# A change to a kernel

A Trainium2 kernel in Tile for eight cores. Each change is traced through the code before it is run; then its result is given, and at the end why.

## The reference

~~~python
import math
import jax, jax.numpy as jnp
from jax import lax
import numpy as np
D_MODEL = 1024
BATCH = 1
SEQ = 2048
DEPTH = 1
MIX_WIDTH = D_MODEL
SB_WIDTH = D_MODEL // 2
SB_HEADS = 8
SB_HEAD_DIM = SB_WIDTH // SB_HEADS
POOL_WIDTH = MIX_WIDTH - SB_WIDTH
POOL_WINDOWS = (2, 4, 8, 16)
POOL_GROUPS = len(POOL_WINDOWS)
POOL_GROUP_DIM = POOL_WIDTH // POOL_GROUPS
IN_WIDTH = 3 * SB_WIDTH + POOL_WIDTH
D_FF = -(-8 * D_MODEL // (3 * 256)) * 256
Q_BLOCK = 128
N_MOD = 6
EPS = 1e-6
kernel_name = "hybrid_stickbreak_pool_block"
def rmsnorm(x, g):
    xf = x.astype(jnp.float32)
    y = xf * lax.rsqrt(jnp.mean(xf * xf, axis=-1, keepdims=True) + EPS)
    return (y * g.astype(jnp.float32)).astype(x.dtype)
def stick_breaking_attention(q, k, v):
    S = q.shape[2]
    inv_sqrt = 1.0 / math.sqrt(q.shape[-1])
    outs = []
    for i in range(S // Q_BLOCK):
        L = (i + 1) * Q_BLOCK
        qb = q[:, :, i * Q_BLOCK:L].astype(jnp.float32)
        kb = k[:, :, :L].astype(jnp.float32)
        vb = v[:, :, :L].astype(jnp.float32)
        z = jnp.einsum('bhqd,bhkd->bhqk', qb, kb) * inv_sqrt
        t_idx = i * Q_BLOCK + jnp.arange(Q_BLOCK)[:, None]
        s_idx = jnp.arange(L)[None, :]
        mask = s_idx < t_idx
        log1m = jnp.where(mask, -jax.nn.softplus(z), 0.0)
        after = lax.cumsum(log1m, axis=3, reverse=True) - log1m
        logw = jax.nn.log_sigmoid(z) + after
        w = jnp.where(mask, jnp.exp(jnp.where(mask, logw, 0.0)), 0.0)
        outs.append(jnp.einsum('bhqk,bhkd->bhqd', w, vb))
    return jnp.concatenate(outs, axis=2).astype(v.dtype)
def pooling_mixer(u, w_pool, pool_scale):
    B, S, P = u.shape
    uf = u.astype(jnp.float32)
    cs = jnp.concatenate([jnp.zeros((B, 1, P), jnp.float32), jnp.cumsum(uf, axis=1)], axis=1)
    t = jnp.arange(S)
    parts = []
    for g, win in enumerate(POOL_WINDOWS):
        sl = slice(g * POOL_GROUP_DIM, (g + 1) * POOL_GROUP_DIM)
        lo = jnp.maximum(t + 1 - win, 0)
        cnt = (t + 1 - lo).astype(jnp.float32)
        csg = cs[..., sl]
        mean = (csg[:, 1:] - csg[:, lo]) / cnt[None, :, None]
        parts.append(mean - uf[..., sl])
    pooled = jnp.stack(parts, axis=2)
    y = jnp.einsum('bsgc,gcd->bsgd', pooled, w_pool.astype(jnp.float32)).reshape(B, S, P)
    return (y * pool_scale.astype(jnp.float32)).astype(u.dtype)
def setup_float32(seed: int = 0) -> dict:
    key = jax.random.key(0)
    ks = jax.random.split(key, 16)
    f32 = jnp.float32
    def nrm(k, shape, fan_in):
        return jax.random.normal(k, shape, f32) * fan_in ** -0.5
    def gain(k):
        return 1.0 + 0.05 * jax.random.normal(k, (DEPTH, D_MODEL), f32)
    return {
        "x": jax.random.normal(ks[0], (BATCH, SEQ, D_MODEL), f32),
        "c": jax.random.normal(ks[1], (BATCH, D_MODEL), f32),
        "w_cond": nrm(ks[2], (DEPTH, D_MODEL, N_MOD * D_MODEL), D_MODEL),
        "b_cond": 0.01 * jax.random.normal(ks[3], (DEPTH, N_MOD * D_MODEL), f32),
        "g_mix_pre": gain(ks[4]),
        "g_mix_post": gain(ks[5]),
        "w_in": nrm(ks[6], (DEPTH, D_MODEL, IN_WIDTH), D_MODEL),
        "w_pool": nrm(ks[7], (DEPTH, POOL_GROUPS, POOL_GROUP_DIM, POOL_GROUP_DIM), POOL_GROUP_DIM),
        "pool_scale": 1.0 + 0.1 * jax.random.normal(ks[8], (DEPTH, POOL_WIDTH), f32),
        "w_out": nrm(ks[9], (DEPTH, MIX_WIDTH, D_MODEL), MIX_WIDTH),
        "g_ffn_pre": gain(ks[10]),
        "g_ffn_post": gain(ks[11]),
        "w_gate": nrm(ks[12], (DEPTH, D_MODEL, D_FF), D_MODEL),
        "w_up": nrm(ks[13], (DEPTH, D_MODEL, D_FF), D_MODEL),
        "w_down": nrm(ks[14], (DEPTH, D_FF, D_MODEL), D_FF),
    }
def reference_float32(x, c, w_cond, b_cond, g_mix_pre, g_mix_post, w_in, w_pool, pool_scale,
              w_out, g_ffn_pre, g_ffn_post, w_gate, w_up, w_down):
    B, S, D = x.shape
    for l in range(DEPTH):
        mod = jax.nn.silu(c) @ w_cond[l] + b_cond[l]
        shift_m, scale_m, gate_m, shift_f, scale_f, gate_f = [
            m[:, None, :] for m in jnp.split(mod, N_MOD, axis=-1)]
        h = rmsnorm(x, g_mix_pre[l]) * (1.0 + scale_m) + shift_m
        proj = h @ w_in[l]
        q, k, v, u = jnp.split(proj, [SB_WIDTH, 2 * SB_WIDTH, 3 * SB_WIDTH], axis=-1)
        to_heads = lambda a: a.reshape(B, S, SB_HEADS, SB_HEAD_DIM).transpose(0, 2, 1, 3)
        attn = stick_breaking_attention(to_heads(q), to_heads(k), to_heads(v))
        attn = attn.transpose(0, 2, 1, 3).reshape(B, S, SB_WIDTH)
        pool = pooling_mixer(u, w_pool[l], pool_scale[l])
        mix = jnp.concatenate([attn, pool], axis=-1) @ w_out[l]
        x = x + gate_m * rmsnorm(mix, g_mix_post[l])
        h = rmsnorm(x, g_ffn_pre[l]) * (1.0 + scale_f) + shift_f
        f = (jax.nn.silu(h @ w_gate[l]) * (h @ w_up[l])) @ w_down[l]
        x = x + gate_f * rmsnorm(f, g_ffn_post[l])
    return x
_drawn_inputs = setup_float32
def setup_float32(seed=0):
    import zlib
    import numpy as np
    out = dict(_drawn_inputs(seed))
    spreads = {}
    factors = {'b_cond': 3.724}
    for name, (base, spread) in spreads.items():
        noise = np.random.default_rng([zlib.crc32(name.encode()), seed]).standard_normal(out[name].shape)
        drawn = base * np.exp(spread * noise) if base else spread * noise
        out[name] = __import__('jax').numpy.asarray(drawn.astype(out[name].dtype))
    for name, factor in factors.items():
        out[name] = (out[name] * factor).astype(out[name].dtype)
    return out
def setup_inputs():
    return {k: jnp.asarray(v).astype(jnp.bfloat16) for k, v in setup_float32(0).items()}
def reference(**inputs):
    out = reference_float32(**{k: v.astype(jnp.float32) for k, v in inputs.items()})
    return jax.tree.map(lambda v: v.astype(jnp.bfloat16), out)
~~~

## The kernel

This version passes the check below. Lines that stand in the diff are not repeated here, as marked.

~~~python
import numpy as np
import ml_dtypes
from concourse import mybir
import concourse.bass as bass
from concourse.masks import make_identity
A = mybir.AluOpType
F = mybir.ActivationFunctionType
AX = mybir.AxisListType
BF = mybir.dt.bfloat16
F32 = mybir.dt.float32
EPS = 1e-6
WINS = (2, 4, 8, 16)
NFF = 22
NKT = 8
def input_shard_spec():
    eight = ("core_a", "core_b", "hbm")
    return {"w_cond": (None, eight, None), "c": (None, eight)}
def _bands():
    main = np.zeros((8, 2, 128, 4, 128), np.float32)
    halo = np.zeros((8, 3, 128, 4, 128), np.float32)
    j = np.arange(128)
    for r in range(8):
        for c in range(2):
            t = c * 1024 + r * 128 + j
            for g, win in enumerate(WINS):
                cnt = np.minimum(t + 1, win).astype(np.float32)
                for i in range(128):
                    main[r, c, i, g] = np.where((i <= j) & (i > j - win), 1.0 / cnt, 0.0) - (i == j)
                for p in range(16):
                    row = np.where(p - 16 > j - win, 1.0 / cnt, 0.0)
                    if r > 0:
                        halo[r, c, (r - 1) * 16 + p, g] = row
                    elif c == 1:
                        halo[r, 2, 7 * 16 + p, g] = row
# ... lines 35 to 50 stand in the diff
            n = cc.remote_dma_broadcast_einops(dst, src, remote_sem=cc.sems[0], rearrange="R p S f -> S p R f")
            cc.wait_inc(cc.sems[0], n, acquire=[dst])
    with tc.sbuf_pool(name="sb", bufs=1) as sb, tc.psum_pool(name="ps", bufs=1) as ps:
        def pd():
            return ps.tile([128, 1024], F32, name="d", bufs=1)
# ... lines 56 to 64 stand in the diff
        win_t = regA[:, 0:16384].rearrange("p (k f) -> p k f", k=8)
        wc_t = regA[:, 16384:22528]
        wup = regA[:].rearrange("p (k f) -> p k f", k=8)
        wgate_t = sb.tile([128, 22528], BF, name="wgate")
        wgate = wgate_t[:].rearrange("p (k f) -> p k f", k=8)
        wout = sb.tile([128, 8, 1024], BF, name="wout")
        wpool = sb.tile([128, 4, 128], BF, name="wpool")
        xs = sb.tile([128, 2, 1024], BF, name="xs")
        band = sb.tile([128, 5, 4, 128], BF, name="band")
        ident = sb.tile([128, 128], BF, name="ident")
        onesb = sb.tile([128, 128], BF, name="onesb")
        onesf = sb.tile([128, 1], F32, name="onesf")
        nhalf = sb.tile([128, 1], F32, name="nhalf")
        maskb = sb.tile([128, 128], BF, name="maskb")
# ... lines 79 to 141 stand in the diff
                    nc.scalar.activation(hT[:, k], tp[:, k * 128:(k + 1) * 128], F.Identity, bias=sh[:, k:k + 1], scale=a[:, k:k + 1])
# ... lines 143 to 252 stand in the diff
                nc.tensor.matmul(pp[:, gs], lhsT=us[:, c, gs], rhs=band[:, c, g], start=True, stop=False, skip_group_check=True)
                if c == 0:
                    nc.tensor.matmul(pp[:, gs], lhsT=hal[:, 0, gs], rhs=band[:, 2, g], start=False, stop=True, skip_group_check=True)
                else:
                    nc.tensor.matmul(pp[:, gs], lhsT=hal[:, 1, gs], rhs=band[:, 3, g], start=False, stop=False, skip_group_check=True)
# ... lines 258 to 263 stand in the diff
                nc.tensor.matmul(py[:, gs], lhsT=wpool[:, g], rhs=pl[:, gs], start=True, stop=True, skip_group_check=True)
# ... lines 265 to 292 stand in the diff
                for k in range(8):
                    for q in range(4):
                        W = wgate if q < 2 else wup
# ... lines 296 to 329 stand in the diff
~~~

## The check

Each version is built for the chip and then run in the instruction-level simulator with its race detector on. The run must end, and the outputs must be finite and agree with the reference within bounds. A version can fail by a data race, a semaphore race, a deadlock, NaN or inf, wrong values, a read of memory that it has not written, or a refusal by the build. The simulator fills memory that was never written with NaN and refuses most reads of bytes that still belong to an earlier tile. Tile gives a tile its slot at its first write; tiles of one tag take their slots in the order in which the code first writes them, while other ready work may be reordered; a deadlock over slots is found when the kernel is built.

## Change 1, to the kernel above

~~~diff
--- before.py
+++ after.py
@@ -35,16 +35,20 @@
     t = np.concatenate([main, halo], axis=1).transpose(0, 2, 1, 3, 4).reshape(1024, 5 * 512)
     return np.ascontiguousarray(t.astype(ml_dtypes.bfloat16))
 def kernel(tc, ins, outs):
+    with tc.manual_schedule(engines={mybir.EngineType.PE, mybir.EngineType.Activation, mybir.EngineType.DVE, mybir.EngineType.Pool, mybir.EngineType.SP}):
+        _body(tc, ins, outs)
+def _body(tc, ins, outs):
     nc = tc.nc
     G = [list(range(8))]
     out = outs[0]
     x = ins["x"]
     w_in = ins["w_in"]
-    pid = nc.sync.partition_id()
     bands_d = nc.inline_tensor(_bands(), name="bands")
-    def ag(dst, src, pat):
+    def ag(dst, src, pat, between=None):
         with tc.collective(replica_groups=G, shared_outs=[dst], sems=1) as cc:
             n = cc.remote_dma_broadcast_einops(dst, src, remote_sem=cc.sems[0], repeat=pat)
+            if between is not None:
+                between()
             cc.wait_inc(cc.sems[0], n, acquire=[dst])
     def a2a(dst, src):
         with tc.collective(replica_groups=G, shared_outs=[dst], sems=1) as cc:
@@ -56,9 +60,9 @@
         def pg():
             return ps.tile([128, 512], F32, name="g", bufs=2)
         def pz():
-            return ps.tile([128, 512], F32, name="z", tag="z", bufs=3)
+            return ps.tile([128, 512], F32, name="z", bufs=2)
         def pt():
-            return ps.tile([128, 1024], BF, name="t", tag="z", bufs=3)
+            return ps.tile([128, 1024], BF, name="t", bufs=1)
         def pa():
             return ps.tile([128, 512], F32, name="av", bufs=1)
         regA = sb.tile([128, 22528], BF, name="regA")
@@ -79,63 +83,53 @@
         ccol = sb.tile([128, 1], BF, name="ccol")
         vrow = sb.tile([128, 128], BF, name="vrow")
         vcol = sb.tile([128, 128], F32, name="vcol")
-        nc.scalar.dma_start(out=ccol[:], in_=ins["c"][0, :].rearrange("(p o) -> p o", o=1))
-        nc.gpsimd.memset(vrow[:], 0.0)
+        rcv = [sb.tile([128, 8, 192], BF, name=f"rcv{c}") for c in range(2)]
+        kk = sb.tile([128, 2048], BF, name="kk")
+        us = sb.tile([128, 2, 512], BF, name="us")
+        hal = sb.tile([128, 2, 512], BF, name="hal")
+        scr = sb.tile([128, 1024], F32, name="scr")
+        mods = sb.tile([128, 48], F32, name="mods")
+        acol = sb.tile([128, 2, 8], F32, name="acol")
+        sc = sb.tile([128, 1], BF, name="sc")
+        sg0 = sb.tile([128, 1], F32, name="sg0")
+        nc.vector.memset(nhalf[:], -0.5)
+        nc.scalar.activation(sg0[:], nhalf[:], F.Sigmoid)
+        nc.vector.memset(onesb[:], 1.0)
+        nc.vector.memset(onesf[:], 1.0)
+        nc.vector.memset(vrow[:], 0.0)
+        make_identity(nc, ident[:])
+        nc.sync.dma_start(out=ccol[:], in_=ins["c"][0, :].rearrange("(p o) -> p o", o=1))
+        nc.sync.dma_start(out=wc_t[:, 0:1024], in_=ins["w_cond"][0, :, 0:1024])
+        nc.sync.dma_start(out=wc_t[:, 1024:2048], in_=ins["w_cond"][0, :, 1024:2048])
+        pid = nc.sync.partition_id()
+        nc.sync.dma_start(out=xs[:, 0], in_=x[0, bass.ds(pid * 128, 128), :])
         nc.scalar.dma_start(out=vrow[0:48, :], in_=ins["b_cond"][0, :].rearrange("(r f) -> r f", f=128))
         for i, n in enumerate(("g_mix_pre", "g_mix_post", "g_ffn_pre", "g_ffn_post")):
             nc.scalar.dma_start(out=vrow[48 + 8 * i:56 + 8 * i, :], in_=ins[n][0, :].rearrange("(r f) -> r f", f=128))
         nc.scalar.dma_start(out=vrow[80:84, :], in_=ins["pool_scale"][0, :].rearrange("(r f) -> r f", f=128))
-        nc.sync.dma_start(out=wc_t[:, 0:2048], in_=ins["w_cond"][0, :, 0:2048])
-        for c in range(2):
-            nc.sync.dma_start(out=xs[:, c], in_=x[0, bass.ds(pid * 128 + c * 1024, 128), :])
-        for k in range(8):
-            stg = sb.tile([128, 1024], BF, name="stg", bufs=2)
-            nc.sync.dma_start(out=stg[:], in_=w_in[0, k * 128:(k + 1) * 128, 0:1024])
-            nc.sync.dma_start(out=win_t[:, k, 1024:1536], in_=w_in[0, k * 128:(k + 1) * 128, 1024:1536])
-            nc.vector.tensor_copy(win_t[:, k, 0:1024].rearrange("p (h g f) -> p g h f", h=8, g=2), stg[:].rearrange("p (g h f) -> p g h f", g=2, h=8))
-        nc.sync.dma_start(out=win_t[:, :, 1536:2048], in_=w_in[0, :, 1536:2048].rearrange("(k p) f -> p k f", p=128))
-        nc.sync.dma_start(out=wc_t[:, 2048:6144], in_=ins["w_cond"][0, :, 2048:6144])
-        nc.sync.dma_start(out=band[:].rearrange("p a g f -> p (a g f)"), in_=bands_d[bass.ds(pid * 128, 128), :])
-        nc.sync.dma_start(out=wpool[:], in_=ins["w_pool"][0].rearrange("g k d -> k g d"))
-        nc.sync.dma_start(out=wout[:], in_=ins["w_out"][0].rearrange("(k p) f -> p k f", p=128))
-        make_identity(nc, ident[:])
-        nc.vector.memset(onesb[:], 1.0)
-        nc.vector.memset(onesf[:], 1.0)
-        nc.vector.memset(nhalf[:], -0.5)
-        nc.gpsimd.memset(maskb[:], 0.0)
-        nc.gpsimd.affine_select(maskb[:], maskb[:], [[-1, 128]], A.is_gt, -1e30, base=0, channel_multiplier=1)
-        def rstd_of(ms, name):
-            t = sb.tile([128, 1], F32, name=name, bufs=2)
-            nc.vector.tensor_scalar(t[:], ms, 1.0 / 1024, EPS, A.mult, A.add)
-            r = sb.tile([128, 1], F32, name=name + "r", bufs=2)
+        def load_win(k):
+            nc.sync.dma_start(out=win_t[:, k, 0:1536], in_=w_in[0, k * 128:(k + 1) * 128, 0:1536])
+        load_win(0)
+        load_win(1)
+        def ms_tile():
+            return sb.tile([128, 1], F32, name="ms", bufs=4)
+        def rstd_a(ms):
+            t = sb.tile([128, 1], F32, name="rt", bufs=2)
+            if len(ms) == 1:
+                nc.vector.tensor_scalar(t[:], ms[0], EPS, None, A.add)
+            else:
+                nc.vector.tensor_scalar(t[:], ms[0], ms[1], EPS, A.add, A.add)
+            return t
+        def rstd_b(t):
+            r = sb.tile([128, 1], F32, name="rr", bufs=2)
             nc.gpsimd.tensor_tensor(r[:], t[:], nhalf[:], A.pow)
             return r
-        sc = sb.tile([128, 1], BF, name="sc")
-        sg0 = sb.tile([128, 1], F32, name="sg0")
-        nc.scalar.activation(sg0[:], ccol[:], F.Sigmoid)
-        nc.vector.tensor_tensor(sc[:], ccol[:], sg0[:], A.mult)
-        vt = pt()
-        nc.tensor.transpose(vt[:, 0:128], vrow[:], ident[:])
-        nc.vector.tensor_copy(vcol[:], vt[:, 0:128])
-        mods = sb.tile([128, 48], F32, name="mods")
-        def mod_part(lo, hi, nm):
-            n = hi - lo
-            pm = pa()
-            for j in range(lo, hi):
-                nc.tensor.matmul(pm[:, j - lo:j - lo + 1], lhsT=wc_t[:, j * 128:(j + 1) * 128], rhs=sc[:], start=True, stop=True)
-            ms = sb.tile([128, n], F32, name=nm + "s")
-            nc.vector.tensor_copy(ms[:], pm[:, 0:n])
-            mg = sb.tile([128, 8, n], F32, name=nm + "g")
-            ag(mg[:], ms[:], "R p f -> S p R f")
-            nc.vector.tensor_reduce(mods[:, lo:hi], mg[:].rearrange("p r f -> p f r"), AX.X, A.add)
-            nc.vector.tensor_tensor(mods[:, lo:hi], mods[:, lo:hi], vcol[:, lo:hi], A.add)
-        mod_part(0, 16, "ma")
-        acol = sb.tile([128, 2, 8], F32, name="acol")
-        nc.vector.scalar_tensor_tensor(acol[:, 0], mods[:, 8:16], 1.0, vcol[:, 48:56], A.add, A.mult)
-        def norm_T(src_bf, a, sh, eng2):
+        def transp8(src_bf):
             tp = pt()
             for k in range(8):
                 nc.tensor.transpose(tp[:, k * 128:(k + 1) * 128], src_bf[:, k * 128:(k + 1) * 128], ident[:])
+            return tp
+        def evac_mod(tp, a, sh):
             hT = sb.tile([128, 8, 128], BF, name="hT", bufs=2)
             for k in range(8):
                 if k % 2 == 0:
@@ -143,110 +137,179 @@
                 else:
                     nc.vector.tensor_scalar(hT[:, k], tp[:, k * 128:(k + 1) * 128], a[:, k:k + 1], sh[:, k:k + 1], A.mult, A.add)
             return hT
-        scr = sb.tile([128, 1024], F32, name="scr")
-        rcv = [sb.tile([128, 8, 192], BF, name=f"rcv{c}") for c in range(2)]
-        kk = sb.tile([128, 2048], BF, name="kk")
-        nc.gpsimd.memset(kk[64:128, :], 0.0)
-        us = sb.tile([128, 2, 512], BF, name="us")
-        hal = sb.tile([128, 2, 512], BF, name="hal")
-        hTs = []
-        for c in range(2):
-            ms = sb.tile([128, 1], F32, name="ms", bufs=2)
-            nc.scalar.activation(scr[:], xs[:, c], F.Square, accum_out=ms[:])
-            r = rstd_of(ms[:], "rx")
+        nc.scalar.activation(sg0[:], ccol[:], F.Sigmoid)
+        nc.vector.tensor_tensor(sc[:], ccol[:], sg0[:], A.mult)
+        def mod_mm(lo, hi, tile):
+            for j in range(lo, hi):
+                nc.tensor.matmul(tile[:, j - lo:j - lo + 1], lhsT=wc_t[:, j * 128:(j + 1) * 128], rhs=sc[:], start=True, stop=True)
+        def mod_fin(lo, hi, mg):
+            nc.vector.tensor_reduce(mods[:, lo:hi], mg[:].rearrange("p r f -> p f r"), AX.X, A.add)
+            nc.vector.tensor_tensor(mods[:, lo:hi], mods[:, lo:hi], vcol[:, lo:hi], A.add)
+        pm = pa()
+        mod_mm(0, 16, pm)
+        msa = sb.tile([128, 16], F32, name="msa")
+        mga = sb.tile([128, 8, 16], F32, name="mga")
+        nc.vector.tensor_copy(msa[:], pm[:, 0:16])
+        nc.vector.tensor_copy(win_t[:, 2, 0:1], msa[:, 0:1])
+        for k in range(2, 4):
+            load_win(k)
+        nc.sync.dma_start(out=xs[:, 1], in_=x[0, bass.ds(pid * 128 + 1024, 128), :])
+        for k in range(4, 8):
+            load_win(k)
+        nc.sync.dma_start(out=win_t[:, 0:4, 1536:2048], in_=w_in[0, 0:512, 1536:2048].rearrange("(k p) f -> p k f", p=128))
+        nc.sync.dma_start(out=win_t[:, 4:8, 1536:2048], in_=w_in[0, 512:1024, 1536:2048].rearrange("(k p) f -> p k f", p=128))
+        for q in range(4):
+            nc.sync.dma_start(out=wc_t[:, 2048 + q * 1024:3072 + q * 1024], in_=ins["w_cond"][0, :, 2048 + q * 1024:3072 + q * 1024])
+        nc.sync.dma_start(out=band[:].rearrange("p a g f -> p (a g f)"), in_=bands_d[bass.ds(pid * 128, 128), :])
+        nc.sync.dma_start(out=wpool[:], in_=ins["w_pool"][0].rearrange("g k d -> k g d"))
+        for k in range(8):
+            nc.sync.dma_start(out=wout[:, k], in_=ins["w_out"][0, k * 128:(k + 1) * 128, :])
+        xns = []
+        def x_chain(c):
+            ms = ms_tile()
+            nc.scalar.activation(scr[:], xs[:, c], F.Square, scale=1.0 / 32, accum_out=ms[:])
+            r = rstd_b(rstd_a([ms[:]]))
             xn = sb.tile([128, 1024], BF, name="xn", bufs=1)
             nc.vector.tensor_scalar(xn[:], xs[:, c], r[:], None, A.mult)
-            hTs.append(norm_T(xn, acol[:, 0], mods[:, 0:8], None))
-        for c in range(2):
-            hT = hTs[c]
+            xns.append(xn)
+        ag(mga[:], msa[:], "R p f -> S p R f", between=lambda: x_chain(0))
+        vt = pt()
+        nc.tensor.transpose(vt[:, 0:128], vrow[:], ident[:])
+        nc.vector.tensor_copy(vcol[:], vt[:, 0:128])
+        tp0 = transp8(xns[0])
+        mod_fin(0, 16, mga)
+        nc.vector.scalar_tensor_tensor(acol[:, 0], mods[:, 8:16], 1.0, vcol[:, 48:56], A.add, A.mult)
+        hT0 = evac_mod(tp0, acol[:, 0], mods[:, 0:8])
+        nc.gpsimd.memset(maskb[:], 0.0)
+        nc.gpsimd.affine_select(maskb[:], maskb[:], [[-1, 128]], A.is_gt, -1e30, base=0, channel_multiplier=1)
+        nc.gpsimd.memset(kk[64:128, 0:1024], 0.0)
+        x_chain(1)
+        NM = 3
+        mbuf = [sb.tile([128, 513], F32, name=f"m{i}") for i in range(NM)]
+        pbuf = [sb.tile([128, 513], F32, name=f"P{i}") for i in range(3)]
+        for i in range(NM):
+            nc.vector.memset(mbuf[i][:, 512:513], 1.0)
+        def proj_units(c, hT):
             qk = pd()
             vp = pg()
             for k in range(8):
                 for h in range(8):
-                    nc.tensor.matmul(qk[:, h * 128:(h + 1) * 128],
-                                     lhsT=win_t[:, k, h * 128:(h + 1) * 128],
+                    nc.tensor.matmul(qk[:, h * 128:(h + 1) * 128], lhsT=win_t[:, k, h * 128:(h + 1) * 128],
                                      rhs=hT[:, k], start=(k == 0 and h % 4 == 0), stop=(k == 7), skip_group_check=True)
                 nc.tensor.matmul(vp[:], lhsT=hT[:, k], rhs=win_t[:, k, 1024:1536], start=(k == 0), stop=(k == 7))
+                yield
             snd = sb.tile([128, 8, 192], BF, name="snd", bufs=1)
-            nc.scalar.copy(snd[:, 0:4, 0:128], qk[:, 0:512].rearrange("p (h t) -> p h t", h=4))
-            nc.vector.tensor_copy(snd[:, 4:8, 0:128], qk[:, 512:1024].rearrange("p (h t) -> p h t", h=4))
+            sv = snd[:].rearrange("p (a b) f -> p b a f", b=2)
+            qv = qk[:].rearrange("p (g a t) -> p g a t", g=2, a=4)
+            for b in range(2):
+                nc.scalar.copy(sv[0:64, b, :, 0:128], qv[64 * b:64 * b + 64, 0])
+                nc.vector.tensor_copy(sv[64:128, b, :, 0:128], qv[64 * b:64 * b + 64, 1])
             nc.vector.tensor_copy(snd[:, :, 128:192], vp[:].rearrange("p (h f) -> p h f", h=8))
             a2a(rcv[c][:], snd[:])
             nc.scalar.copy(kk[0:64, c * 1024:(c + 1) * 1024].rearrange("p (r t) -> p r t", r=8), rcv[c][64:128, :, 0:128])
-            up = pg()
-            for k in range(8):
-                nc.tensor.matmul(up[:], lhsT=hT[:, k], rhs=win_t[:, k, 1536:2048], start=(k == 0), stop=(k == 7))
-            nc.scalar.copy(us[:, c], up[:])
-        ag(hal[:], us[112:128, :, :], "R p c f -> S (R p) c f")
-        mod_part(16, 48, "mb")
-        nc.vector.scalar_tensor_tensor(acol[:, 1], mods[:, 32:40], 1.0, vcol[:, 64:72], A.add, A.mult)
+            yield
+        def u_units(hTs):
+            for c in range(2):
+                up = pg()
+                for k in range(8):
+                    nc.tensor.matmul(up[:], lhsT=hTs[c][:, k], rhs=win_t[:, k, 1536:2048], start=(k == 0), stop=(k == 7))
+                    if k % 2 == 1:
+                        yield
+                nc.vector.tensor_copy(us[:, c], up[:])
+            ag(hal[:], us[112:128, :, :], "R p c f -> S (R p) c f")
+            yield
         gg = []
-        for i, (mo, go) in enumerate(((16, 56), (40, 72))):
-            gc = sb.tile([128, 8], F32, name=f"gc{i}")
-            nc.vector.tensor_tensor(gc[:], mods[:, mo:mo + 8], vcol[:, go:go + 8], A.mult)
-            gp = pd()
-            for k in range(8):
-                dg = sb.tile([128, 128], BF, name="dg", bufs=2)
-                nc.vector.tensor_scalar(dg[:], ident[:], gc[:, k:k + 1], None, A.mult)
-                nc.tensor.matmul(gp[:, k * 128:(k + 1) * 128], lhsT=onesb[:], rhs=dg[:], start=True, stop=True, skip_group_check=True)
-            g = sb.tile([128, 1024], BF, name=f"gg{i}")
-            nc.scalar.copy(g[:], gp[:])
-            gg.append(g)
-        for lo in range(0, 2816, 512):
-            hi = min(lo + 512, 2816)
-            nc.sync.dma_start(out=wgate[:, :, lo:hi], in_=ins["w_gate"][0, :, lo:hi].rearrange("(k p) f -> p k f", p=128))
-            nc.sync.dma_start(out=wup[:, :, lo:hi], in_=ins["w_up"][0, :, lo:hi].rearrange("(k p) f -> p k f", p=128))
-        NM = 3
-        mbuf = [sb.tile([128, 513], F32, name=f"m{i}") for i in range(NM)]
-        pbuf = [sb.tile([128, 513], F32, name=f"P{i}") for i in range(4)]
-        for i in range(NM):
-            nc.vector.memset(mbuf[i][:, 512:513], 1.0)
-        cnt = [0]
-        def attention(c):
-            av = pa()
-            snd2 = sb.tile([128, 8, 64], BF, name="snd2", bufs=1)
-            rcv2 = sb.tile([128, 8, 64], BF, name="rcv2", bufs=1)
-            for i in range(8):
-                L = (c * 8 + i + 1) * 128
-                nb = L // 128
-                prev = None
-                for j in range((L - 1) // 512, -1, -1):
-                    lo, hi = j * 512, min(j * 512 + 512, L)
-                    n = hi - lo
-                    diag = hi == L
-                    z = pz()
-                    nc.tensor.matmul(z[:, 0:n], lhsT=rcv[c][:, i, 0:128], rhs=kk[:, lo:hi], start=True, stop=not diag, skip_group_check=True)
-                    if diag:
-                        nc.tensor.matmul(z[:, n - 128:n], lhsT=ident[:], rhs=maskb[:], start=False, stop=True, skip_group_check=True)
-                    q = cnt[0]
-                    cnt[0] += 1
-                    m = mbuf[q % NM]
-                    P = pbuf[q % 4]
-                    o = 512 - n
-                    nc.scalar.activation(m[:, o:512], z[:, 0:n], F.Sigmoid, scale=-0.125)
-                    nc.vector.tensor_tensor_scan(P[:, o:513][:, ::-1], m[:, o:513][:, ::-1], onesf[:].to_broadcast([128, n + 1]),
-                                                 1.0 if prev is None else prev, A.mult, A.mult)
-                    prev = P[:, o:o + 1]
-                    w = sb.tile([128, 512], BF, name="w", bufs=3)
-                    nc.gpsimd.tensor_tensor(w[:, 0:n], P[:, o + 1:513], P[:, o:512], A.subtract)
-                    tp = pt()
-                    for b in range(n // 128):
-                        nc.tensor.transpose(tp[:, b * 128:(b + 1) * 128], w[:, b * 128:(b + 1) * 128], ident[:])
-                    wT = sb.tile([128, 512], BF, name="wT", bufs=3)
-                    if q % 2 == 0:
-                        nc.scalar.copy(wT[:, 0:n], tp[:, 0:n])
-                    else:
-                        nc.vector.tensor_copy(wT[:, 0:n], tp[:, 0:n])
-                    for b in range(n // 128):
-                        sblk = lo // 128 + b
-                        nc.tensor.matmul(av[:, i * 64:(i + 1) * 64], lhsT=wT[:, b * 128:(b + 1) * 128],
-                                         rhs=rcv[sblk // 8][:, sblk % 8, 128:192],
-                                         start=(diag and b == 0), stop=(j == 0 and b == n // 128 - 1), skip_group_check=True)
-            nc.vector.tensor_copy(snd2[:].rearrange("p i f -> p (i f)"), av[:])
-            a2a(rcv2[:], snd2[:])
-            return rcv2
-        def mixer(c, rcv2):
-            mixT = sb.tile([128, 8, 128], BF, name="mixT", bufs=1)
+        def mods_b():
+            pm = pg()
+            mod_mm(16, 48, pm)
+            msb = sb.tile([128, 32], F32, name="msb")
+            mgb = sb.tile([128, 8, 32], F32, name="mgb")
+            nc.vector.tensor_copy(msb[:], pm[:, 0:32])
+            yield
+            ag(mgb[:], msb[:], "R p f -> S p R f")
+            mod_fin(16, 48, mgb)
+            nc.vector.scalar_tensor_tensor(acol[:, 1], mods[:, 32:40], 1.0, vcol[:, 64:72], A.add, A.mult)
+            yield
+            for i, (mo, go) in enumerate(((16, 56), (40, 72))):
+                gc = sb.tile([128, 8], F32, name=f"gc{i}")
+                nc.vector.tensor_tensor(gc[:], mods[:, mo:mo + 8], vcol[:, go:go + 8], A.mult)
+                gp = pd()
+                for k in range(8):
+                    dg = sb.tile([128, 128], BF, name="dg", bufs=2)
+                    nc.vector.tensor_scalar(dg[:], ident[:], gc[:, k:k + 1], None, A.mult)
+                    nc.tensor.matmul(gp[:, k * 128:(k + 1) * 128], lhsT=onesb[:], rhs=dg[:], start=True, stop=True, skip_group_check=True)
+                    if k % 4 == 3:
+                        yield
+                g = sb.tile([128, 1024], BF, name=f"gg{i}")
+                nc.scalar.copy(g[:], gp[:])
+                gg.append(g)
+        pieces = []
+        for tb in range(16):
+            L = (tb + 1) * 128
+            top = (L - 1) // 512
+            for j in range(top, -1, -1):
+                lo, hi = j * 512, min(j * 512 + 512, L)
+                pieces.append(dict(tb=tb, lo=lo, n=hi - lo, diag=hi == L, first=j == top, last=j == 0))
+        NC0 = sum(p["tb"] < 8 for p in pieces)
+        NP = len(pieces)
+        avt = {}
+        def att_z(q):
+            p = pieces[q]
+            tb, lo, n = p["tb"], p["lo"], p["n"]
+            z = pz()
+            nc.tensor.matmul(z[:, 0:n], lhsT=rcv[tb // 8][:, tb % 8, 0:128], rhs=kk[:, lo:lo + n], start=True, stop=not p["diag"], skip_group_check=True)
+            if p["diag"]:
+                nc.tensor.matmul(z[:, n - 128:n], lhsT=ident[:], rhs=maskb[:], start=False, stop=True, skip_group_check=True)
+            m = mbuf[q % NM]
+            P = pbuf[q % 3]
+            o = 512 - n
+            nc.scalar.activation(m[:, o:512], z[:, 0:n], F.Sigmoid, scale=-0.125)
+            nc.vector.tensor_tensor_scan(P[:, o:513][:, ::-1], m[:, o:513][:, ::-1], onesf[:].to_broadcast([128, n + 1]),
+                                         1.0 if p["first"] else pieces[q - 1]["carry"], A.mult, A.mult)
+            p["carry"] = P[:, o:o + 1]
+            p["w"] = w = sb.tile([128, 512], BF, name="w", bufs=5)
+            nc.gpsimd.tensor_tensor(w[:, 0:n], P[:, o + 1:513], P[:, o:512], A.subtract)
+        def att_T(q):
+            p = pieces[q]
+            n = p["n"]
+            tp = pt()
+            for b in range(n // 128):
+                nc.tensor.transpose(tp[:, b * 128:(b + 1) * 128], p["w"][:, b * 128:(b + 1) * 128], ident[:])
+            p["wT"] = wT = sb.tile([128, 512], BF, name="wT", bufs=3)
+            if q % 4 == 1:
+                nc.vector.tensor_copy(wT[:, 0:n], tp[:, 0:n])
+            else:
+                nc.scalar.copy(wT[:, 0:n], tp[:, 0:n])
+        def att_av(q):
+            p = pieces[q]
+            tb, lo, n = p["tb"], p["lo"], p["n"]
+            c, i = tb // 8, tb % 8
+            if c not in avt:
+                avt[c] = pa()
+            for b in range(n // 128):
+                sblk = lo // 128 + b
+                nc.tensor.matmul(avt[c][:, i * 64:(i + 1) * 64], lhsT=p["wT"][:, b * 128:(b + 1) * 128],
+                                 rhs=rcv[sblk // 8][:, sblk % 8, 128:192],
+                                 start=(p["first"] and b == 0), stop=(p["last"] and b == n // 128 - 1), skip_group_check=True)
+        LT, LA = 3, 4
+        snd2s = {}
+        def att_done(c):
+            snd2s[c] = sb.tile([128, 8, 64], BF, name="snd2", bufs=1)
+            nc.vector.tensor_copy(snd2s[c][:].rearrange("p i f -> p (i f)"), avt[c][:])
+        def att_steps():
+            for s in range(NP + LA):
+                if s < NP:
+                    att_z(s)
+                if 0 <= s - LT < NP:
+                    att_T(s - LT)
+                if 0 <= s - LA < NP:
+                    att_av(s - LA)
+                    if s - LA == NC0 - 1:
+                        att_done(0)
+                    if s - LA == NP - 1:
+                        att_done(1)
+                yield s
+        def pool_units(c, mixT):
             pp = pg()
             for g in range(4):
                 gs = slice(g * 128, (g + 1) * 128)
@@ -258,6 +321,7 @@
                     nc.tensor.matmul(pp[:, gs], lhsT=hal[:, 0, gs], rhs=band[:, 4, g], start=False, stop=True, skip_group_check=True)
             pl = sb.tile([128, 512], BF, name="pl", bufs=1)
             nc.vector.tensor_copy(pl[:], pp[:])
+            yield
             py = pg()
             for g in range(4):
                 gs = slice(g * 128, (g + 1) * 128)
@@ -265,28 +329,55 @@
             for g in range(4):
                 gs = slice(g * 128, (g + 1) * 128)
                 nc.vector.tensor_scalar(mixT[:, 4 + g], py[:, gs], vcol[:, 80 + g:81 + g], None, A.mult)
+            yield
+        res = {}
+        def mixer_units(c):
+            mixT = sb.tile([128, 8, 128], BF, name="mixT", bufs=1)
+            yield from pool_units(c, mixT)
+            yield "mx"
+            mx = [pg(), pg()]
+            def mm(ks):
+                for k in ks:
+                    for h in range(2):
+                        nc.tensor.matmul(mx[h][:], lhsT=mixT[:, k], rhs=wout[:, k, h * 512:(h + 1) * 512],
+                                         start=(k == 4), stop=(k == 3))
+            mm((4, 5))
+            yield
+            mm((6, 7))
+            yield "attn"
+            rcv2 = sb.tile([128, 8, 64], BF, name="rcv2", bufs=1)
+            a2a(rcv2[:], snd2s[c][:])
+            yield
             tp = pt()
             for k in range(4):
                 nc.tensor.transpose(tp[:, k * 128:(k + 1) * 128], rcv2[:, 2 * k:2 * k + 2, :].rearrange("p a f -> p (a f)"), ident[:])
             nc.scalar.copy(mixT[:, 0:4].rearrange("p k t -> p (k t)"), tp[:, 0:512])
-            mx = pd()
-            for k in (4, 5, 6, 7, 0, 1, 2, 3):
-                for h in range(2):
-                    nc.tensor.matmul(mx[:, h * 512:(h + 1) * 512], lhsT=mixT[:, k], rhs=wout[:, k, h * 512:(h + 1) * 512],
-                                     start=(k == 4), stop=(k == 3))
+            yield
+            mm((0, 1))
+            mm((2, 3))
             x1 = sb.tile([128, 1024], F32, name=f"x1{c}")
-            ms = sb.tile([128, 1], F32, name="ms", bufs=2)
-            nc.scalar.activation(scr[:], mx[:], F.Square, accum_out=ms[:])
-            r = rstd_of(ms[:], "rm")
-            nc.vector.scalar_tensor_tensor(x1[:], mx[:], r[:], gg[0][:], A.mult, A.mult)
+            ms = [ms_tile(), ms_tile()]
+            for h in range(2):
+                nc.scalar.activation(scr[:, h * 512:(h + 1) * 512], mx[h][:], F.Square, scale=1.0 / 32, accum_out=ms[h][:])
+            r = rstd_b(rstd_a([ms[0][:], ms[1][:]]))
+            yield
+            for h in range(2):
+                hs = slice(h * 512, (h + 1) * 512)
+                nc.vector.scalar_tensor_tensor(x1[:, hs], mx[h][:], r[:], gg[0][:, hs], A.mult, A.mult)
             nc.vector.tensor_tensor(x1[:], x1[:], xs[:, c], A.add)
-            ms2 = sb.tile([128, 1], F32, name="ms", bufs=2)
-            nc.scalar.activation(scr[:], x1[:], F.Square, accum_out=ms2[:])
-            r2 = rstd_of(ms2[:], "rf")
+            yield
+            ms2 = ms_tile()
+            nc.scalar.activation(scr[:], x1[:], F.Square, scale=1.0 / 32, accum_out=ms2[:])
+            r2 = rstd_b(rstd_a([ms2[:]]))
             xn = sb.tile([128, 1024], BF, name="xn", bufs=1)
             nc.vector.tensor_scalar(xn[:], x1[:], r2[:], None, A.mult)
-            return x1, norm_T(xn, acol[:, 1], mods[:, 24:32], None)
-        def ffn(c, x1, h2T):
+            yield
+            tp = transp8(xn)
+            h2T = evac_mod(tp, acol[:, 1], mods[:, 24:32])
+            res[c] = (x1, h2T)
+            yield
+        def ffn_units(c):
+            x1, h2T = res[c]
             hff = sb.tile([128, NFF, 128], BF, name="hff", bufs=1)
             for j in range(NFF // 2):
                 gu = pg()
@@ -296,34 +387,101 @@
                         f = (2 * j + q % 2) * 128
                         nc.tensor.matmul(gu[:, q * 128:(q + 1) * 128], lhsT=W[:, k, f:f + 128], rhs=h2T[:, k],
                                          start=(k == 0 and q == 0), stop=(k == 7), skip_group_check=True)
+                    if k % 2 == 1 and k < 7:
+                        yield
                 sg = sb.tile([128, 256], F32, name="sg", bufs=2)
-                nc.scalar.activation(sg[:], gu[:, 0:256], F.Sigmoid)
-                nc.vector.tensor_tensor(sg[:], sg[:], gu[:, 0:256], A.mult)
+                if c == 0:
+                    nc.scalar.activation(sg[:], gu[:, 0:256], F.Sigmoid)
+                    nc.vector.tensor_tensor(sg[:], sg[:], gu[:, 0:256], A.mult)
+                else:
+                    nc.scalar.activation(sg[:], gu[:, 0:256], F.Silu)
                 nc.vector.tensor_tensor(hff[:, 2 * j:2 * j + 2].rearrange("p a t -> p (a t)"), sg[:], gu[:, 256:512], A.mult)
+                yield
+            gu_done[0] = 1
             dn = pd()
             for f in range(NFF):
-                if f % 2 == 0:
-                    wd = sb.tile([128, 2, 1024], BF, name="wd", bufs=3)
-                    nc.sync.dma_start(out=wd[:], in_=ins["w_down"][0, f * 128:(f + 2) * 128, :].rearrange("(a p) d -> p a d", p=128))
+                wd = wd_tiles.pop(0)
                 for h in range(2):
-                    nc.tensor.matmul(dn[:, h * 512:(h + 1) * 512], lhsT=hff[:, f], rhs=wd[:, f % 2, h * 512:(h + 1) * 512],
+                    nc.tensor.matmul(dn[:, h * 512:(h + 1) * 512], lhsT=hff[:, f], rhs=wd[:, h * 512:(h + 1) * 512],
                                      start=(f == 0), stop=(f == NFF - 1))
-            ms = sb.tile([128, 1], F32, name="ms", bufs=2)
-            nc.scalar.activation(scr[:], dn[:], F.Square, accum_out=ms[:])
-            r = rstd_of(ms[:], "ro")
+                yield
+            ms = ms_tile()
+            nc.scalar.activation(scr[:], dn[:], F.Square, scale=1.0 / 32, accum_out=ms[:])
+            r = rstd_b(rstd_a([ms[:]]))
+            yield
             nc.vector.scalar_tensor_tensor(scr[:], dn[:], r[:], gg[1][:], A.mult, A.mult)
             nc.vector.tensor_tensor(xs[:, c], scr[:], x1[:], A.add)
-            return xs[:, c]
-        def gather(c, o):
+            yield
+        def gather(c):
             ga = wgate_t[:, c * 8192:(c + 1) * 8192].rearrange("p (r f) -> p r f", r=8)
-            ag(ga, o, "R p f -> S p R f")
+            ag(ga, xs[:, c], "R p f -> S p R f")
             for h in range(4):
                 nc.scalar.dma_start(out=out[0, c * 1024 + h * 256:c * 1024 + (h + 1) * 256, :].rearrange("(r p) f -> p r f", p=128), in_=ga[:, h * 2:(h + 1) * 2])
-        r0 = attention(0)
-        x10, h0 = mixer(0, r0)
-        r1 = attention(1)
-        o0 = ffn(0, x10, h0)
-        x11, h1 = mixer(1, r1)
-        o1 = ffn(1, x11, h1)
-        gather(0, o0)
-        gather(1, o1)
+        def take(g, n=1):
+            v = None
+            for _ in range(n):
+                try:
+                    v = next(g)
+                except StopIteration:
+                    return "end"
+            return v
+        def drain(g):
+            while take(g) != "end":
+                pass
+        p0 = proj_units(0, hT0)
+        take(p0, 3)
+        tp1 = transp8(xns[1])
+        hT1 = evac_mod(tp1, acol[:, 0], mods[:, 0:8])
+        drain(p0)
+        nc.gpsimd.memset(kk[64:128, 1024:2048], 0.0)
+        p1 = proj_units(1, hT1)
+        take(p1, 3)
+        att = att_steps()
+        uu = u_units([hT0, hT1])
+        mb = mods_b()
+        early = [(p1, 1)] * 7 + [(uu, 2)] * 6 + [(mb, 2)] * 20
+        for lo in range(0, 2816, 256):
+            for W, nm in ((wgate, "w_gate"), (wup, "w_up")):
+                for kq in range(4):
+                    nc.sync.dma_start(out=W[:, 2 * kq:2 * kq + 2, lo:lo + 256],
+                                      in_=ins[nm][0, kq * 256:(kq + 1) * 256, lo:lo + 256].rearrange("(k p) f -> p k f", p=128))
+        wd_tiles = []
+        gu_done = [0]
+        for c in range(2):
+            for f in range(NFF):
+                wd = sb.tile([128, 1024], BF, name="wd", bufs=6)
+                nc.sync.dma_start(out=wd[:], in_=ins["w_down"][0, f * 128:(f + 1) * 128, :])
+                wd_tiles.append(wd)
+        m0 = mixer_units(0)
+        f0 = None
+        ei = 0
+        done_m0 = False
+        for s in att:
+            while ei < len(early):
+                g, n = early[ei]
+                ei += 1
+                if take(g, n) != "end":
+                    break
+            else:
+                if not done_m0:
+                    if s >= NC0 + LA + 1 or s < NC0 + LA - 3:
+                        if take(m0) == "end":
+                            done_m0 = True
+                else:
+                    if f0 is None:
+                        f0 = ffn_units(0)
+                    take(f0, 3)
+        m1 = mixer_units(1)
+        while True:
+            v = take(m1)
+            if v == "end":
+                break
+            if v == "mx":
+                while gu_done[0] == 0 and take(f0) != "end":
+                    pass
+            else:
+                take(f0, 2)
+        drain(f0)
+        drain(ffn_units(1))
+        gather(0)
+        gather(1)
~~~

### Trace

1. Hunks in order.
 - The body is wrapped in `tc.manual_schedule` over PE, Activation, DVE, Pool and SP. `ag` gains `between`.
 - PSUM: tag `z` goes from 3 shared slots to 2, and `t` gets its own slot.
 - Setup: the loads are reordered, the `stg` permutation is gone, `win_t[:, k, 0:1536]` is loaded straight, a one-column copy goes into `win_t[:, 2, 0:1]`, and the norm is split into `rstd_a`/`rstd_b`.
 - Projection, u, second modulation, attention, mixer and ffn become generators. `snd` packing changes, `pbuf` goes 4 to 3, `w` 3 to 5, and `wd` becomes [128, 1024] with 6 slots.
 - The tail is a driver: `take`, `drain`, the `early` list, all `w_gate`/`w_up`/`w_down` loads, then `for s in att`.

2. PSUM banks of 2 KiB: `d` 1024 fp32 is 2, `g` 2, `z` 2, `t` 1024 bf16 is 1, `av` 1. The total is 8, which fits.

3. SBUF bytes per partition, large tiles:
 - `regA` and `wgate` 90112, `wout` 16384, `wpool`, `xs` and `band` 10240, the 128-wide constants about 1536.
 - `rcv` 6144, `kk` 4096, `us` and `hal` 4096, `scr` 4096, `xn` 2048, `hT` 4096, `snd` 3072, `gg` 4096.
 - `m` and `P` 12312, `w` 5120, `wT` 3072, `snd2` and `rcv2` 2048, `mixT` 2048, `pl` 1024.
 - `x1` 8192, `hff` 5632, `sg` 2048, `wd` 12288, gathers and `dg` 2048.
 
 The sum is about 205.8 thousand, and small tiles add about one thousand. The Trainium skill's SBUF page gives about 208 KiB usable, 212992 bytes, so it fits.

4. Does the new head layout agree? Block h of `qk` is columns h*128 of q then k, so blocks 0 to 3 hold q head pairs and 4 to 7 hold k head pairs. `sv[0:64, b, :, 0:128]` takes `qv[64 * b:64 * b + 64, 0]`, which is q of head 2a+b, and rows 64:128 take k. `kk[0:64]` is copied from `rcv[c][64:128]`. Rows 64:128 of `kk` are zeroed per half before use. The layout is right.

5. Norm: Square with scale 1/32 sums x²/1024, then EPS is added, then the power -0.5 is taken. This equals the old arithmetic.

6. Slots in code order. `xn` (1): `transp8(xns[0])` precedes `x_chain(1)`. `t` (1): each use is copied out before the next. `av` (1): `pm` is copied to `msa`, then `avt[0]` is read by `att_done(0)` at s = 15, and `avt[1]` starts at s = 16. `w` (5): step s needs the slot of w(s-5), read at step s-2. `wT` (3): written at one step, read at the next.

7. Attention trips: 4 + 8 = 12 pieces for tb < 8, then 12 + 16, so NC0 = 12 and NP = 40; s runs 0 to 43. The carry is `P[:, o:o + 1]` of piece q-1, and `pbuf` rotates by 3, so it survives. Column 512 of each `mbuf` is 1.0, as the scan needs.

8. Driver trips. `p1` has had 3 of its 8 k units before the loop. It takes one unit at each of s = 0 to 5 and ends at s = 6. `uu` takes two units at each of s = 6 to 9 and ends at s = 10. `mb` runs at s = 10 to 12 and ends at s = 13. `m0` starts at s = 17, since `s >= NC0 + LA + 1`, and ends at s = 28. `f0` then gets 3 units at each of s = 29 to 43, 45 in all. 44 of those are the gate/up units, so `gu_done[0]` is 1 before `m1` opens its two `g` tiles. No `g` tile is held across a third request.

9. Is there a slot cycle over `wd`? All 44 loads come in code before any reader, with 6 slots, so SP stops at the seventh load until `dn` reads. PE does not need a later SP load to reach `dn`. The queue of the remote DMAs is not printed. If they went through SP, `m0`'s exchange would stand behind that load. The one-column copy, which holds back the SP loads until `msa` exists, suggests that the exchanges leave elsewhere. That leaves a possibility, not a finding.

10. Who holds `regA` when? `win_t = regA[:, 0:16384]`, `wc_t = regA[:, 16384:22528]`, and `wup = regA[:].rearrange("p (k f) -> p k f", k=8)` is the same bytes. Before the change the `w_up` loads came after both projections, both u products and `mod_part(16, 48, "mb")`. Now `nc.sync.dma_start(out=W[:, 2 * kq:2 * kq + 2, lo:lo + 256], ...)` is traced straight after `take(p1, 3)`, ahead of `for s in att`. Do the reads of `win_t` and `wc_t` precede it?

11. A generator's body is traced only when it is taken. Traced before the loads: all of `p0`, and k = 0, 1, 2 of `p1`. Traced after the loads, inside the loop:
 - `p1` k = 3 to 7, reading `win_t[:, k, h * 128:(h + 1) * 128]` and `win_t[:, k, 1024:1536]`.
 - all of `uu`, reading `win_t[:, k, 1536:2048]` for both chunks.
 - `mod_mm(16, 48, pm)`, reading `wc_t` columns 2048 to 6143.

12. Numbers. `win_t[:, 3, 0]` is `regA` column 6144, which is `wup[:, 2, 512]` (2 * 2816 + 512). `wc_t` column 2048 is `regA` column 18432, which is `wup[:, 6, 1536]`. The eleven values of `lo` times four `kq` cover all 22528 columns, so every one of those late reads hits bytes that `w_up` has replaced.

13. Could the loads land later and leave the reads right? Dependencies follow code order on the same tile: the DMA write precedes the matmul read, so the matmul is made to wait for the DMA. The loads themselves wait only for reads already traced (`p0`, `p1` k < 3, `mod_mm(0, 16, pm)`). There is no race and no cycle: SP reaches the loads, and PE waits for them, then reads `w_up`. The bytes are written and belong to the same tile, so no memory check fires.

14. Effect: five eighths of the q, k, v sums of chunk 1 and all of u use up-projection weights, and `mods[:, 16:48]`, which holds the mixer gate and all three FFN modulations, is a product with the wrong matrix. The values are of ordinary size and finite, since `w_up` and `w_in` have the same scale. The output differs grossly from the reference.

15. Remaining places: the gather reuses `wgate` after `ffn_units(1)` is drained; `rr` has at most two live tiles between `m1` and `f0`; `scr` is written and read within one unit in ffn. These close. `F.Silu` in the second ffn is an ACT function listed by the Trainium skill's ScalarE page.

16. Weighing: the early `w_up` load over `regA` is certain on every schedule, because the ordering itself enforces the wrong data. The `wd` stall on SP is only a possible hang, dependent on an unprinted queue. The forecast is a run that ends with finite but wrong values.

Verdict before the run: it gives wrong values (chance of passing: 4 in 100).

### Result

The version gave wrong values.

~~~text
AssertionError: relative error 1.077790e+00 > 2e-2
assert 1.0777897884290422 < 0.02
~~~

## Trying a fix

Steps 10 to 14 found this fault: relative error 1.077790e+00 against 2e-2 is `wup` replacing `win_t` and `wc_t` before late reads of `p1`, `uu` and `mb`. A repair must trace `w_up` after those reads, with `w_down` behind it, lest the six `wd` slots block SP.

~~~diff
--- before.py
+++ after.py
@@ -440,17 +440,21 @@
         uu = u_units([hT0, hT1])
         mb = mods_b()
-        early = [(p1, 1)] * 7 + [(uu, 2)] * 6 + [(mb, 2)] * 20
-        for lo in range(0, 2816, 256):
-            for W, nm in ((wgate, "w_gate"), (wup, "w_up")):
+        def load_ff(W, nm):
+            for lo in range(0, 2816, 256):
                 for kq in range(4):
                     nc.sync.dma_start(out=W[:, 2 * kq:2 * kq + 2, lo:lo + 256],
                                       in_=ins[nm][0, kq * 256:(kq + 1) * 256, lo:lo + 256].rearrange("(k p) f -> p k f", p=128))
+        load_ff(wgate, "w_gate")
         wd_tiles = []
         gu_done = [0]
-        for c in range(2):
-            for f in range(NFF):
-                wd = sb.tile([128, 1024], BF, name="wd", bufs=6)
-                nc.sync.dma_start(out=wd[:], in_=ins["w_down"][0, f * 128:(f + 1) * 128, :])
-                wd_tiles.append(wd)
+        def late_loads():
+            load_ff(wup, "w_up")
+            for c in range(2):
+                for f in range(NFF):
+                    wd = sb.tile([128, 1024], BF, name="wd", bufs=6)
+                    nc.sync.dma_start(out=wd[:], in_=ins["w_down"][0, f * 128:(f + 1) * 128, :])
+                    wd_tiles.append(wd)
+            yield
+        early = [(p1, 1)] * 7 + [(uu, 2)] * 6 + [(mb, 2)] * 20 + [(late_loads(), 1)]
         m0 = mixer_units(0)
         f0 = None
~~~

`mb` ends at s = 13 and `late_loads` is taken in that same pass, after every read of `win_t` and `wc_t`, and long before `f0` starts at s = 29. `m0` was not due at s = 13, so no other trip count moves. SP reaches all of `w_up` before the seventh `wd` load, so the slot stall cannot block the gate/up products. Space is unchanged. The remaining risk is a second value error hidden behind the large one. Chance of passing: 88 in 100.

The patched version passed the check.

The pass confirms the cure: `w_up` now comes after the last read of `win_t` and `wc_t`, and `w_down` stays behind it, an order that the six `wd` slots need. It gives up only the early issue of those two weights; `w_gate` still comes early. The printed lines show no other place to mend. The patched version was not run on a chip, and the run did not test the place of `w_down` alone.

## Why change 1 failed

The deciding rule is that a read of a tile gets the last write before it in code order, through any view. It comes from Tile's dependency tracking, and a generator's code order is the order of its takes. Before the change, the `w_up` loads followed both u products and `mod_part(16, 48, "mb")` in straight code. A chip would compute the same wrong values, since the program itself orders them (not run there).

The trace in hindsight. Steps 10 to 14 decided it: step 11 listed the late reads and step 12 the overlap. Recounted: 6144 - 5632 = 512 and 18432 - 16896 = 1536; the end of `mb` at s = 13 and the 44 gate/up units also hold.

Step 13 is false in "The loads themselves wait only for reads already traced": they also wait for earlier writes of `regA`, such as the `w_cond` loads into `wc_t[:, 2048 + q * 1024:3072 + q * 1024]`. The conclusion stands.

Step 9's `wd` doubt rested on an unprinted queue and a guess from the one-column copy. The failing version was built and its run ended, so the early loads caused no hang there. The patched version still traces all 44 loads on six slots before any reader, and it passed.

To carry over. When straight code becomes generators, find where each body is taken, and check that a load into a buffer shared by several views stays after the last taken read of the older view.
